# A change to a kernel

A Trainium2 kernel in Tile. Each change is traced through the code before it is run; then its result is given, and at the end why.

## The inputs

From the reference program:

~~~python
D_MODEL = 2048
BATCH = 1
SEQ = 256
DEPTH = 2
N_EVEN = (DEPTH + 1) // 2
N_ODD = DEPTH // 2
NORM_EPS = 1e-6
NEG_INF = -1e30
FORCE_SCORE = 1e30
TINY = 1e-30
D_A = D_MODEL
A_DK = 128
A_HEADS = D_A // 128
A_DV = D_A // A_HEADS
A_QK = A_HEADS * A_DK
A_CHUNK = 64
D_B = D_MODEL
B_HEADS = 16
B_DH = D_B // B_HEADS
B_KV = 4
B_HPG = B_HEADS // B_KV
B_KVW = B_KV * B_DH
CMP_LEN = 32
CMP_STRIDE = 16
SEL_LEN = 64
SEL_TOPK = 16
WIN = 512
WIN_QB = 128
SEL_QB = 32
D_RNN = 2560
RG_BLOCKS = 10
RG_BS = D_RNN // RG_BLOCKS
CONV_W = 4
RG_C = 8.0
EVEN_SIZES = (A_QK, A_QK, D_A, D_A, D_B, B_KVW, B_KVW, B_KVW, B_KVW, B_KVW, B_KVW, 3 * B_HEADS, D_B)
EVEN_IN = sum(EVEN_SIZES)
EVEN_SPLIT_AT = tuple(int(v) for v in np.cumsum(EVEN_SIZES)[:-1])
EVEN_MIX = D_A + D_B
kernel_name = "hybrid_hgrn2_nsa_rglru_trunk"
_first_inputs = setup_inputs
_narrow_inputs = setup_inputs
~~~

The reference program's inputs, by name, type and shape:

~~~text
x: float32 [1, 256, 2048]
norm_w: float32 [2, 2048]
final_norm_w: float32 [2048]
even_w_in: float32 [1, 2048, 15408]
even_w_out: float32 [1, 4096, 2048]
hgrn_lb_logits: float32 [1, 2048]
hgrn_norm_w: float32 [1, 2048]
cmp_pe_k: float32 [1, 32, 128]
cmp_w1_k: float32 [1, 4096, 128]
cmp_w2_k: float32 [1, 128, 128]
cmp_pe_v: float32 [1, 32, 128]
cmp_w1_v: float32 [1, 4096, 128]
cmp_w2_v: float32 [1, 128, 128]
odd_w_in: float32 [1, 2048, 5120]
odd_w_out: float32 [1, 2560, 2048]
rg_conv_w: float32 [1, 4, 2560]
rg_conv_b: float32 [1, 2560]
rg_w_a: float32 [1, 10, 256, 256]
rg_b_a: float32 [1, 2560]
rg_w_i: float32 [1, 10, 256, 256]
rg_b_i: float32 [1, 2560]
rg_lambda: float32 [1, 2560]
~~~

## The kernel

This version passes the check below.

~~~python
from contextlib import ExitStack, nullcontext
import numpy as np
import concourse.bass as bass
import concourse.tile as tile
from concourse import mybir
from concourse._compat import with_exitstack
F32 = mybir.dt.float32
F32R = mybir.dt.float32r
U8 = mybir.dt.uint8
AF = mybir.ActivationFunctionType
ALU = mybir.AluOpType
AX = mybir.AxisListType
PSUM = bass.MemoryType.PSUM
P = 128
T = 256
D = 2048
KT = D // P
UC = 256
KC = 4
EPS = 1e-6
WARM = 4
NEG = -1e30
TINY = 1e-30
HEADS = 16
SLOPES = [2.0 ** (-8.0 * (i + 1) / HEADS) for i in range(HEADS)]
SCALE = 128 ** -0.5
RNT = 20
AHEAD = 600
V_NW0, V_NW1, V_FW, V_LB, V_GAIN = 0, 16, 32, 48, 64
V_CW, V_CB, V_BA, V_BI, V_LAM = 80, 160, 180, 200, 220
V_PEK, V_PEV = 240, 272
NV = 304
C_ID, C_D0, C_D1, C_ROW, C_HEAD, NCONST = 0, 128, 400, 928, 929, 931
def shape_constants():
    c = np.zeros((P, NCONST), np.float32)
    i = np.arange(P)
    c[:, C_ID:C_ID + P] = np.eye(P)
    def follows(w, d):
        n = 4 if d else 2
        t = i[(i // w) % n >= max(d, 1)]
        return ((i[:, None] // (n * w) == t[None, :] // (n * w)) & (i[:, None] // w == t[None, :] // w - max(d, 1)))
    m = np.zeros((P, 4, 192), np.float32)
    m[:, 0, :64] = follows(1, 0)
    for r, w in ((1, 2), (2, 8)):
        m[:, r] = np.concatenate([follows(w, d) for d in (1, 2, 3)], axis=1)
    m[:, 3, :64] = follows(32, 0)
    ends = np.arange(16) * 16 + 31
    def dist(t, s):
        d = (t[:, None] - s[None, :]).astype(np.float32)
        return np.where(d >= 0, -d, np.float32(NEG))
    cmp0, cmp1 = dist(i, ends), dist(i + P, ends)
    cmp0[:, 15] = cmp1[:, 15] = NEG
    cmp0[:31] = 0.0
    near, far = dist(i, i), dist(i + P, i)
    c[:, C_D0:C_D0 + 272] = np.concatenate([cmp0, near, near], 1)
    c[:, C_D1:C_D1 + 528] = np.concatenate([cmp1, far, far, near, near], 1)
    c[:, C_ROW] = i >= 31
    for h in range(2):
        c[:, C_HEAD + h] = i // 16 % 2 == h
    return c, m
@with_exitstack
def trunk_kernel(ctx: ExitStack, tc: tile.TileContext, x, vecs, consts, blocks, w_in, w_vg, w_out,
                 w1, w2, o_in, o_gate, o_out, out):
    nc = tc.nc
    V, S, TE = nc.vector, nc.scalar, nc.tensor
    ctx.enter_context(tc.manual_schedule(engines={mybir.EngineType.PE}))
    cst = ctx.enter_context(tc.tile_pool(name="cst", bufs=1))
    raw = ctx.enter_context(tc.tile_pool(name="raw", bufs=4))
    spl = ctx.enter_context(tc.tile_pool(name="spl", bufs=3))
    acc = ctx.enter_context(tc.tile_pool(name="acc", bufs=2, space=PSUM))
    sd = ctx.enter_context(tc.tile_pool(name="sd", bufs=4, space=PSUM))
    def bank():
        return sd.tile([P, 512], F32, name="sb")
    vec = cst.tile([P, NV], F32, name="vec")
    con = cst.tile([P, NCONST], F32, name="con")
    w2_sb = cst.tile([P, 2, P], F32, name="w2_sb")
    hx = cst.tile([P, KT, 2, T], F32R, name="hx")
    rB = cst.tile([P, T], F32, name="rB")
    rT = cst.tile([P, 2], F32, name="rT")
    ssum = cst.tile([P, 2, T], F32, name="ssum")
    ones = cst.tile([P, P], F32, name="ones")
    eps = cst.tile([P, 1], F32, name="eps")
    V.memset(ones, 1.0)
    V.memset(eps, EPS)
    ident = con[:, C_ID:C_ID + P]
    def vcol(base, n=1):
        return vec[:, base:base + n]
    beside = []
    def start(chain):
        beside.append([chain, 0])
        advance(beside[-1])
    def advance(entry):
        try:
            entry[1] = next(entry[0])
        except StopIteration:
            beside.remove(entry)
    def tick():
        for entry in list(beside):
            entry[1] -= 1
            if entry[1] <= 0:
                advance(entry)
    def drain():
        while beside:
            tick()
    def split(dst_h, dst_l, src):
        S.copy(dst_h, src)
        V.tensor_tensor(dst_l, src, dst_h, op=ALU.subtract)
    def chunk(src, cols=KC * UC, pool=spl):
        r = raw.tile([P, KC * UC], F32, name="wr")
        nc.sync.dma_start(r[:, :cols] if len(src.shape) == 2 else
                          r[:, :cols].rearrange("p (k c) -> p k c", k=src.shape[1]), src)
        w = pool.tile([P, 2, KC * UC], F32R, name="w")
        with tc.high_priority(offset=AHEAD):
            split(w[:, 0, :cols], w[:, 1, :cols], r[:, :cols])
        return w
    def mm3(o, ah, al, bh, bl, start, stop):
        TE.matmul(o, ah, bh, start=start, stop=False, skip_group_check=True)
        TE.matmul(o, ah, bl, start=False, stop=False, skip_group_check=True)
        TE.matmul(o, al, bh, start=False, stop=stop, skip_group_check=True)
    def mm2(o, a, b, start, stop):
        TE.matmul(o, a[:, 0], b, start=start, stop=False, skip_group_check=True)
        TE.matmul(o[:, 0], a[:, 1], b[:, 0], start=False, stop=stop, skip_group_check=True)
    def unit_chunks(ps, srcs, act, cs, tok=False):
        last = len(srcs) - 1
        for c in cs:
            w = first_chunk.pop() if first_chunk else chunk(srcs[c])
            for n in range(2):
                for k in range(KC):
                    a = act(c * KC + k)
                    ns = slice(n * P, n * P + P)
                    wk = w[:, :, k * UC:(k + 1) * UC]
                    first, final = c == 0 and k == 0 and ps not in begun, c == last and k == KC - 1
                    if tok:
                        mm2(ps[:, n], a[:, :, ns], wk, first, final)
                    else:
                        mm2(ps[:, n], wk[:, :, ns], a, first, final)
            tick()
    def unit(srcs, act, tok=False):
        ps = acc.tile([P, 2, 2, T], F32, name="ps")
        unit_chunks(ps, srcs, act, range(len(srcs)), tok)
        return ps
    def two_units(srcs, act):
        pss = [acc.tile([P, 2, 2, T], F32, name="ps") for _ in srcs]
        n = len(srcs[0])
        for cs in (range(n - 1), (n - 1,)):
            for ps, s in zip(pss, srcs):
                unit_chunks(ps, s, act, cs)
        return pss
    def normed(dst, ps, pool, name="sg"):
        t = pool.tile([P, 2, T], F32, name=name)
        S.copy(t, ps[:, :, 1])
        V.tensor_tensor(dst, ps[:, :, 0], t, op=ALU.add)
        V.tensor_tensor(dst, dst, rB2(), op=ALU.mult)
    def normed_tok(dst, ps, pool, name="sg"):
        t = pool.tile([P, 2, UC], F32, name=name)
        for j in range(2):
            S.activation(t[:, j], ps[:, j, 1], AF.Copy, scale=rT[:, j:j + 1])
            V.scalar_tensor_tensor(dst[:, j], ps[:, j, 0], rT[:, j:j + 1], t[:, j], op0=ALU.mult, op1=ALU.add)
    def scaled_split(k, src, wcol):
        S.activation(hx[:, k, 0], src, AF.Copy, scale=wcol)
        V.scalar_tensor_tensor(hx[:, k, 1], src, wcol, hx[:, k, 0], op0=ALU.mult, op1=ALU.subtract)
    x_in = []
    def x_tile(pieces=1):
        c, n = len(x_in), KC // pieces
        xt = x0.tile([P, KC, T], F32, name="xt", bufs=4)
        x_in.append(xt)
        for i in range(0, KC, n):
            nc.sync.dma_start(xt[:, i:i + n], x[:, c * KC + i:c * KC + i + n])
            with tc.high_priority(offset=AHEAD):
                for j in range(i, i + n):
                    scaled_split(c * KC + j, xt[:, j], vcol(V_NW0 + c * KC + j))
            yield
    def begin(src, pieces):
        r = raw.tile([P, KC * UC], F32, name="wr")
        w = spl.tile([P, 2, KC * UC], F32R, name="w")
        n = KC * UC // pieces
        xs = x_tile(pieces)
        for i in range(pieces):
            cs = slice(i * n, (i + 1) * n)
            nc.sync.dma_start(r[:, cs], src[:, cs])
            with tc.high_priority(offset=AHEAD):
                split(w[:, 0, cs], w[:, 1, cs], r[:, cs])
            next(xs)
        first_chunk.append(w)
    first_chunk, begun = [], []
    def h_act(k):
        if k // KC >= len(x_in):
            next(x_tile())
        return hx[:, k]
    def unit_gate():
        ps = acc.tile([P, 2, 512], F32, name="ps")
        cols = UC + 48
        for k0 in range(0, KT, 3):
            n = min(3, KT - k0)
            w = chunk(w_vg[k0:k0 + n].rearrange("k p c -> p k c"), n * cols)
            for j in range(2):
                for k in range(n):
                    a = h_act(k0 + k)
                    ws = slice(k * cols, (k + 1) * cols)
                    ts = slice(j * P, (j + 1) * P)
                    mm3(ps[:, j, :cols], a[:, 0, ts], a[:, 1, ts], w[:, 0, ws], w[:, 1, ws],
                        k0 + k == 0, k0 + k == KT - 1)
            tick()
        return ps
    def even_unit(u, tok=False):
        u -= u > 46
        srcs = [w_in[u, c] for c in range(KT // KC)]
        return unit(srcs, h_act, tok)
    def rB2(n=2):
        return rB.unsqueeze(1).broadcast_to([P, n, T])
    def rms_scale(also_tokens):
        ps = bank()
        for i in range(1 if also_tokens else 2):
            TE.matmul(ps[:, :T], ones, ssum[:, i], start=(i == 0), stop=(also_tokens or i == 1))
        S.activation(rB, ps[:, :T], AF.Sqrt, bias=eps, scale=1.0 / D)
        V.reciprocal(rB, rB)
        if also_tokens:
            p2 = bank()
            for j in range(2):
                TE.matmul(p2[:, 2 * j:2 * j + 2], ssum[:, 0, j * P:(j + 1) * P], ones[:, 0:2],
                          start=(j == 0), stop=(j == 1), skip_group_check=True)
            S.activation(rT, p2.rearrange("p (a b) -> p a b", b=2)[:, 0:2, 0], AF.Sqrt, bias=eps, scale=1.0 / D)
            V.reciprocal(rT, rT)
    def layer_0_scale():
        part = x0.tile([P, 4, T], F32, name="part")
        for c, xt in enumerate(x_in):
            sq = x0.tile([P, KC, T], F32, name="sq", bufs=2)
            S.activation(sq, xt, AF.Square)
            V.tensor_reduce(part[:, c], sq.rearrange("p k t -> p t k"), axis=AX.X, op=ALU.add)
        V.tensor_tensor(part[:, 0:2], part[:, 0:2], part[:, 2:4], op=ALU.add)
        V.tensor_tensor(ssum[:, 0], part[:, 0], part[:, 1], op=ALU.add)
        yield 2
        rms_scale(True)
    nc.sync.dma_start(vec, vecs)
    tc.swap_default_side()
    yp = tc.alloc_tile_pool(name="yp", bufs=10)
    kv = tc.alloc_tile_pool(name="kv", bufs=1)
    tc.swap_default_side()
    x0 = tc.alloc_tile_pool(name="x0", bufs=1)
    def gated(pool, ps, name="tmp"):
        g = pool.tile([P, 2, T], F32, name=name)
        normed(g, ps, pool)
        s = pool.tile([P, 2, T], F32, name="sg")
        S.activation(s, g, AF.Tanh, scale=0.5)
        V.scalar_tensor_tensor(g, s, 1.0, g, op0=ALU.add, op1=ALU.mult)
        return g
    KH = kv.tile([P, 4, 528], F32R, name="KH")
    KL = kv.tile([P, 4, 528], F32R, name="KL")
    VH = kv.tile([P, 2, 2, 512], F32R, name="VH")
    VL = kv.tile([P, 2, 2, 512], F32R, name="VL")
    CV = kv.tile([96, 4, P], F32R, name="CV")
    gates = kv.tile([P, 2, 48], F32, name="gates")
    begin(w_in[40, 0], 2)
    kc_ps = [acc.tile([P, 2, 2, T], F32, name="ps") for _ in range(2)]
    zeros = cst.tile([P, 512], F32, name="zeros")
    V.memset(zeros, 0.0)
    for n in range(WARM):
        TE.matmul(kc_ps[n // 2][:, n % 2].rearrange("p a t -> p (a t)"), ones, zeros, start=True, stop=True,
                  skip_group_check=True)
    begun.extend(kc_ps)
    for c in range(KT // KC):
        for u in range(2):
            unit_chunks(kc_ps[u], [w_in[40 + u, i] for i in range(KT // KC)], h_act, (c,))
            if (c, u) == (2, 0):
                h_act(12)
        if c == 2:
            start(layer_0_scale())
    drain()
    x0.release()
    tc.swap_default_side()
    cm = tc.alloc_tile_pool(name="cm", bufs=2)
    nc.sync.dma_start(w2_sb, w2)
    kcs = []
    for which, vpe in ((0, V_PEK), (1, V_PEV)):
        kc = cm.tile([P, 66, 16], F32, name="kc")
        V.tensor_copy(kc[:, 64:66], vcol(vpe, 32).rearrange("p (a b) -> p a b", b=16))
        for u in range(2):
            ps = kc_ps[u] if which == 0 else even_unit(42 + u)
            normed(kc[:, 32 * u:32 * u + 32].rearrange("p (g m) b -> p g (m b)", g=2), ps, cm)
        kcs.append(kc)
    nc.sync.dma_start(con, consts)
    masks = cst.tile([P, 4, 192], U8, name="masks")
    lb = cst.tile([P, KT], F32, name="lb")
    lb1 = cst.tile([P, KT], F32, name="lb1")
    mk = cm.tile([P, 4, 192], F32, name="mk", bufs=1)
    nc.sync.dma_start(mk, blocks)
    V.tensor_copy(masks, mk)
    e = cm.tile([P, KT], F32, name="e", bufs=1)
    z = cm.tile([P, KT], F32, name="z", bufs=1)
    V.tensor_tensor(e, vcol(V_LB, 16), vcol(V_LB, 16), op=ALU.subtract)
    S.activation(e, e, AF.Exp)
    V.reciprocal(z, e)
    V.tensor_tensor(e, e, z, op=ALU.mult)
    V.tensor_tensor(lb, e, e, op=ALU.subtract)
    V.tensor_scalar(lb1, lb, -1.0, 1.0, op0=ALU.mult, op1=ALU.add)
    lam = vcol(V_LAM, RNT)
    ab = cm.tile([P, RNT], F32, name="ab", bufs=1)
    ex = cm.tile([P, RNT], F32, name="ex", bufs=1)
    zz = cm.tile([P, RNT], F32, name="zz", bufs=1)
    z2 = cm.tile([P, RNT], F32, name="z2", bufs=1)
    po = cm.tile([P, RNT], F32, name="po", bufs=1)
    cpos = cst.tile([P, RNT], F32, name="cpos")
    cneg = cst.tile([P, RNT], F32, name="cneg")
    V.tensor_scalar(ab, lam, -1.0, None, op0=ALU.mult)
    V.tensor_tensor(ab, ab, lam, op=ALU.max)
    S.activation(ex, ab, AF.Exp, scale=-1.0)
    V.tensor_scalar(z2, ex, 2.0, None, op0=ALU.add)
    V.reciprocal(z2, z2)
    V.tensor_tensor(zz, ex, z2, op=ALU.mult)
    V.tensor_tensor(z2, zz, zz, op=ALU.mult)
    V.memset(po, 1.0 / 19.0)
    for n in range(17, 0, -2):
        V.tensor_tensor(po, po, z2, op=ALU.mult)
        V.tensor_scalar(po, po, 1.0 / n, None, op0=ALU.add)
    V.tensor_tensor(po, po, zz, op=ALU.mult)
    V.tensor_scalar(ab, lam, -1.0, 0.0, op0=ALU.mult, op1=ALU.max)
    V.scalar_tensor_tensor(ab, po, 2.0, ab, op0=ALU.mult, op1=ALU.add)
    V.tensor_scalar(cpos, ab, 8.0, None, op0=ALU.mult)
    V.tensor_scalar(cneg, ab, -8.0, None, op0=ALU.mult)
    def compress(which, kc):
        pc = bank()
        for c in range(4):
            r = cm.tile([P, KC * UC], F32, name="w1", bufs=2)
            nc.sync.dma_start(r, w1[which, c])
            for i in range(8):
                b = 8 * c + i
                TE.matmul(pc[:, 66 * (b // 16):66 * (b // 16) + 66], r[:, i * P:(i + 1) * P], kc[:, :, b % 16],
                          start=(b == 0), stop=(b == 31), skip_group_check=True)
            yield 1
        ts = cm.tile([P, 2, 66], F32, name="cs", bufs=1)
        S.copy(ts, pc[:, :132].rearrange("p (a b) -> p a b", a=2))
        bias = cm.tile([P, 1], F32, name="cb", bufs=1)
        V.tensor_tensor(bias, ts[:, 0, 64:65], ts[:, 1, 65:66], op=ALU.add)
        hp = cm.tile([P, 4, 16], F32, name="hp", bufs=1)
        sg = cm.tile([P, 4, 16], F32, name="hs", bufs=1)
        V.memset(hp, 0.0)
        V.tensor_tensor(hp[:, :, 0:15], ts[:, 0, 0:64].rearrange("p (g m) -> p g m", g=4)[:, :, 0:15],
                        ts[:, 1, 0:64].rearrange("p (g m) -> p g m", g=4)[:, :, 1:16], op=ALU.add)
        V.tensor_scalar(hp[:, :, 0:15], hp[:, :, 0:15], bias, None, op0=ALU.add)
        S.activation(sg, hp, AF.Sigmoid)
        V.tensor_tensor(hp, hp, sg, op=ALU.mult)
        yield 2
        pc = bank()
        if which == 0:
            TE.matmul(pc[:, :64], w2_sb[:, 0], hp.rearrange("p g m -> p (g m)"), start=True, stop=True)
            cv = cm.tile([P, 4, 16], F32, name="cv", bufs=1)
            S.copy(cv, pc[:, :64].rearrange("p (g m) -> p g m", g=4))
            split(KH[:, :, 0:16], KL[:, :, 0:16], cv)
        else:
            hp6 = cm.tile([P, 4, 6, 16], F32, name="hp6", bufs=1)
            V.tensor_copy(hp6, hp.unsqueeze(2).broadcast_to([P, 4, 6, 16]))
            for g in range(4):
                TE.matmul(pc[:96, g * P:g * P + P], hp6[:, g].rearrange("p a m -> p (a m)"), w2_sb[:, 1],
                          start=(g == 0), stop=(g == 3), skip_group_check=True)
            cw = cm.tile([96, 4, P], F32, name="cw", bufs=1)
            S.copy(cw, pc[:96].rearrange("p (g d) -> p g d", g=4))
            S.copy(CV, cw)
            V.tensor_tensor(CV[64:96], cw[64:96], CV[64:96], op=ALU.subtract)
    start(compress(0, kcs[0]))
    for br, u0 in ((0, 44), (1, 48)):
        for u in range(2):
            ps = even_unit(u0 + u)
            t = cm.tile([P, 2, T], F32, name="tmp")
            normed(t, ps, cm)
            tv = t.rearrange("p g (b s) -> p g b s", b=2)
            def dst(k):
                return k[:, 2 * u:2 * u + 2, 16:528].rearrange("p g (b r s) -> p g b r s", b=2, r=2)[:, :, :, br]
            split(dst(KH), dst(KL), tv)
        if br == 0:
            start(compress(1, kcs[1]))
    for br, u0 in ((0, 46), (1, 50)):
        for u in range(2):
            t = cm.tile([P, 2, UC], F32, name="tmp")
            if br == 0 and u == 0:
                ps = unit_gate()
                for j in range(2):
                    S.activation(t[:, j], ps[:, j, :UC], AF.Copy, scale=rT[:, j:j + 1])
                    S.activation(gates[:, j], ps[:, j, UC:UC + 48], AF.Sigmoid, scale=rT[:, j:j + 1])
                V.tensor_scalar(gates, gates, 0.5, None, op0=ALU.mult)
            else:
                normed_tok(t, even_unit(u0 + u, tok=True), cm)
            split(VH[:, br, :, u * UC:(u + 1) * UC], VL[:, br, :, u * UC:(u + 1) * UC], t)
    drain()
    cm.release()
    at = tc.alloc_tile_pool(name="at", bufs=2)
    tc.swap_default_side()
    def attention(p, qh, ql):
        g = p // 2
        probs = []
        pc = at.tile([P, 2, 3, 2, 16], F32, name="pc")
        yield 2 + (p == 7)
        for j in range(2):
            nk = 272 if j == 0 else 528
            dd = con[:, C_D0:C_D0 + 272] if j == 0 else con[:, C_D1:C_D1 + 528]
            pr = at.tile([P, 2, nk], F32, name=f"pr{j}")
            mx = at.tile([P, 2, 3], F32, name="mx")
            zs = at.tile([P, 2, 3], F32, name="zs")
            def branch(h, br):
                return (pr[:, h, 0:16] if br == 0 else
                        pr[:, h, 16:nk].rearrange("p (b r s) -> p b r s", r=2, s=P)[:, :, br - 1])
            for h in range(2):
                qs = slice(j * P, (j + 1) * P)
                c0 = 0
                for wdt in ((272,) if j == 0 else (272, 256)):
                    ps = bank()
                    ks = slice(c0, c0 + wdt)
                    mm3(ps[:, :wdt], qh[:, h, qs], ql[:, h, qs], KH[:, g, ks], KL[:, g, ks], True, True)
                    V.scalar_tensor_tensor(pr[:, h, ks], dd[:, ks], SLOPES[2 * p + h] / SCALE, ps[:, :wdt],
                                           op0=ALU.mult, op1=ALU.add)
                    c0 += wdt
                V.tensor_reduce(mx[:, h, 1:3], pr[:, h, 16:nk].rearrange("p (b r s) -> p r b s", r=2, s=P),
                                axis=AX.XY, op=ALU.max)
                if j == 1 and h == 0:
                    yield 1
            V.tensor_reduce(mx[:, :, 0], pr[:, :, 0:16], axis=AX.X, op=ALU.max)
            V.tensor_scalar(mx, mx, -SCALE, None, op0=ALU.mult)
            for h in range(2):
                for br in range(3):
                    S.activation(branch(h, br), branch(h, br), AF.Exp, bias=mx[:, h, br:br + 1], scale=SCALE,
                                 accum_out=zs[:, h, br:br + 1])
            V.reciprocal(zs, zs)
            V.tensor_tensor(zs, zs, gates[:, j, 6 * p:6 * p + 6].rearrange("p (h b) -> p h b", h=2), op=ALU.mult)
            if j == 0:
                V.tensor_tensor(zs[:, :, 0], zs[:, :, 0],
                                con[:, C_ROW:C_ROW + 1].broadcast_to([P, 2]), op=ALU.mult)
            for h in range(2):
                V.tensor_scalar(pc[:, j, :, h], branch(h, 0).unsqueeze(1).broadcast_to([P, 3, 16]), zs[:, h, 0:1], None,
                                op0=ALU.mult)
                for br in range(1, 3):
                    V.tensor_scalar(branch(h, br), branch(h, br), zs[:, h, br:br + 1], None, op0=ALU.mult)
            probs.append(pr)
            yield 1 + j
        vs = slice(g * P, g * P + P)
        todo = []
        for j, pr in enumerate(probs):
            tiles = [(br, b) for br in range(2) for b in range(j + 1)]
            parts = []
            for b0 in range(0, len(tiles), 2):
                pt = bank()
                for i, (br, b) in enumerate(tiles[b0:b0 + 2]):
                    c0 = 16 + b * 256 + br * P
                    for h in range(2):
                        TE.transpose(pt[:, 256 * i + P * h:256 * i + P * h + P], pr[:, h, c0:c0 + P], ident)
                th = at.tile([P, 512], F32R, name="th")
                tl = at.tile([P, 512], F32R, name="tl")
                split(th, tl, pt)
                for i, (br, b) in enumerate(tiles[b0:b0 + 2]):
                    hs_ = slice(256 * i, 256 * i + 256)
                    parts.append((VH[:, br, b, vs], VL[:, br, b, vs], th[:, hs_], tl[:, hs_]))
            todo.append(parts)
            if j == 1:
                pt = bank()
                for i in range(2):
                    TE.transpose(pt[:96, i * P:i * P + P], pc[:, i].rearrange("p a h m -> p (a h m)"), ident)
                ct = at.tile([96, 2, 2, P], F32R, name="ct")
                for h in range(2):
                    src = pt[:96, 0:T].rearrange("p (j t) -> p j t", j=2)
                    hm = con[:96, C_HEAD + h:C_HEAD + h + 1]
                    S.activation(ct[:, :, h], src, AF.Copy, scale=hm)
                    V.scalar_tensor_tensor(ct[32:64, :, h], src[32:64], hm[32:64], ct[32:64, :, h],
                                           op0=ALU.mult, op1=ALU.subtract)
            yield 3 - j
        po = bank()
        for j, parts in enumerate(todo):
            for n, part in enumerate(parts):
                mm3(po[:, 256 * j:256 * j + 256], *part, j == 0 and n == 0, False)
            if j == 1:
                TE.matmul(po, CV[:, g], ct.rearrange("p j h t -> p (j h t)"), start=False, stop=True,
                          skip_group_check=True)
            yield 1
        y = at.tile([P, 2, T], F32, name="tmp")
        V.tensor_tensor(y.rearrange("p h (j t) -> p j h t", j=2), po.rearrange("p (j h t) -> p j h t", j=2, h=2),
                        sils[p].rearrange("p h (j t) -> p j h t", j=2), op=ALU.mult)
        yB.append(y_parts(y))
    def y_parts(y):
        yx = yp.tile([P, 2, 2, T], F32R, name="yx")
        split(yx[:, :, 0], yx[:, :, 1], y)
        return yx
    def hgrn_products(p):
        return (lambda: even_unit(8 + p)), (lambda: even_unit(p)), (lambda: even_unit(16 + p, tok=True))
    def query(p):
        ps = even_unit(32 + p)
        t = at.tile([P, 2, T], F32, name="tmp")
        normed(t, ps, at)
        qh = at.tile([P, 2, T], F32R, name="qh")
        ql = at.tile([P, 2, T], F32R, name="ql")
        split(qh, ql, t)
        start(attention(p, qh, ql))
    def gate(p):
        sils.append(gated(at, even_unit(52 + p), "sil"))
    yB, yA, sils = [], [], []
    for p in range(7):
        query(p)
        if p < 6:
            gate(p)
    query(7)
    gate(6)
    gate(7)
    first = list(hgrn_products(0))
    first[:2] = [lambda ps=f(): ps for f in first[:2]]
    drain()
    at.release()
    kv.release()
    tc.swap_default_side()
    X1 = tc.alloc_tile_pool(name="X1", bufs=1)
    tc.swap_default_side()
    x1 = X1.tile([P, KT, T], F32, name="x1")
    def y_act(ys):
        return lambda k: ys[k // 2][:, k % 2]
    def out_proj_b():
        for u in range(8):
            us = slice(2 * u, 2 * u + 2)
            xr = hg.tile([P, 2, T], F32, name="tmp")
            nc.sync.dma_start(xr, x[:, us])
            ps = unit([w_out[u, 4 + c] for c in range(4)], y_act(yB))
            V.tensor_tensor(x1[:, us], ps[:, :, 0], xr, op=ALU.add)
            V.tensor_tensor(x1[:, us], ps[:, :, 1], x1[:, us], op=ALU.add)
    hg = tc.alloc_tile_pool(name="hg", bufs=2)
    def hgrn_pair(p, ps_f, ps_q, ps_v):
        ps = ps_f()
        g = hg.tile([P, 2, T], F32, name="tmp")
        normed(g, ps, hg)
        f = hg.tile([P, 4, P], F32, name="f")
        k = hg.tile([P, 4, P], F32, name="k")
        f2 = f.rearrange("p (h j) t -> p h (j t)", h=2)
        k2 = k.rearrange("p (h j) t -> p h (j t)", h=2)
        S.activation(f2, g, AF.Sigmoid)
        S.activation(k2, g, AF.Sigmoid, scale=-1.0)
        for h in range(2):
            c = slice(2 * p + h, 2 * p + h + 1)
            V.tensor_scalar(f2[:, h], f2[:, h], lb1[:, c], lb[:, c], op0=ALU.mult, op1=ALU.add)
            V.tensor_scalar(k2[:, h], k2[:, h], lb1[:, c], None, op0=ALU.mult)
        V.tensor_scalar(f, f, TINY, None, op0=ALU.max)
        ps = ps_q()
        g = hg.tile([P, 2, T], F32, name="tmp")
        normed(g, ps, hg)
        s = hg.tile([P, 2, T], F32, name="sg")
        S.activation(s, g, AF.Sigmoid)
        q = hg.tile([P, 4, 192], F32, name="q")
        V.tensor_tensor(q[:, :, 0:P], g.rearrange("p h (j t) -> p (h j) t", t=P),
                        s.rearrange("p h (j t) -> p (h j) t", t=P), op=ALU.mult)
        v = hg.tile([P, 2, UC], F32, name="v")
        start(hgrn(p, q, f, k, v))
        normed_tok(v, ps_v(), hg)
    def hgrn(p, q, f, k, v):
        def halves(t, w):
            return t.rearrange("p j (n a w) -> p (j n) a w", a=2, w=w)
        qe = q[:, :, 0:P].rearrange("p j (n a) -> p j n a", a=2)
        fe = f.rearrange("p j (n a) -> p j n a", a=2)
        qo = q[:, :, P:192]
        qg = hg.tile([P, 4, P], F32, name="qg")
        kg = hg.tile([P, 4, P], F32, name="kg")
        qge = qg.rearrange("p j (n a) -> p j n a", a=2)
        kge = kg.rearrange("p j (n a) -> p j n a", a=2)
        ke = k.rearrange("p j (n a) -> p j n a", a=2)
        V.tensor_tensor(qo, qe[:, :, :, 1], fe[:, :, :, 1], op=ALU.mult)
        V.tensor_tensor(qge[:, :, :, 0], qe[:, :, :, 0], fe[:, :, :, 0], op=ALU.mult)
        V.tensor_tensor(qge[:, :, :, 1], qo, fe[:, :, :, 0], op=ALU.mult)
        V.tensor_tensor(kge[:, :, :, 0], ke[:, :, :, 0], fe[:, :, :, 1], op=ALU.mult)
        V.tensor_copy(kge[:, :, :, 1], ke[:, :, :, 1])
        gend = hg.tile([P, 4 * 64], F32, name="g2")
        V.tensor_tensor(gend.rearrange("p (j n) -> p j n", j=4), fe[:, :, :, 0], fe[:, :, :, 1], op=ALU.mult)
        att = hg.tile([P, 4, P], F32, name="att")
        yield 3
        odd = att.rearrange("p j (n a) -> p j n a", a=2)[:, :, :, 1]
        for b in range(2):
            ps = bank()
            for i in range(2):
                j = 2 * b + i
                TE.matmul(ps[:, 192 * i:192 * i + 192], k[:, j], q[:, j], start=(i == 0), stop=(i == 1),
                          skip_group_check=True)
            pv = ps[:, :384].rearrange("p (j c) -> p j c", j=2)
            V.tensor_tensor(att[:, 2 * b:2 * b + 2], pv[:, :, 0:P],
                            ident.unsqueeze(1).broadcast_to([P, 2, P]), op=ALU.mult)
            V.copy_predicated(odd[:, 2 * b:2 * b + 2], masks[:, 0, 0:64].unsqueeze(1).broadcast_to([P, 2, 64]),
                              pv[:, :, P:192])
        def grow(w, gend):
            nb = 4 * P // (2 * w)
            gp = gend.rearrange("p (n a) -> p n a", a=2)
            qv, kv_ = halves(qg, w), halves(kg, w)
            V.tensor_tensor(qv[:, :, 1], qv[:, :, 1], gp[:, :, 0:1].broadcast_to([P, nb, w]), op=ALU.mult)
            V.tensor_tensor(kv_[:, :, 0], kv_[:, :, 0], gp[:, :, 1:2].broadcast_to([P, nb, w]), op=ALU.mult)
            if w < 64:
                g2 = hg.tile([P, nb], F32, name=f"g{2 * w}", bufs=1)
                V.tensor_tensor(g2, gp[:, :, 0], gp[:, :, 1], op=ALU.mult)
                return g2
        for m, w in ((1, 2), (2, 8)):
            n = P // (4 * w)
            qx = hg.tile([P, 4, 192], F32, name="qx")
            x1_ = qx[:, :, 0:96].rearrange("p j (n c) -> p j n c", n=n)
            x2_ = qx[:, :, 96:160].rearrange("p j (n c) -> p j n c", n=n)
            x3_ = qx[:, :, 160:192].rearrange("p j (n c) -> p j n c", n=n)
            qv = qg.rearrange("p j (n c) -> p j n c", n=n)
            kv_ = kg.rearrange("p j (n c) -> p j n c", n=n)
            gv = gend.rearrange("p (j n a) -> p j n a", j=4, a=4)
            def q_(b):
                return qv[:, :, :, b * w:b * w + w]
            def k_(b):
                return kv_[:, :, :, b * w:b * w + w]
            def g_(b):
                return gv[:, :, :, b:b + 1].broadcast_to([P, 4, n, w])
            S.copy(x1_, qv[:, :, :, w:])
            V.tensor_tensor(x2_[:, :, :, 0:w], q_(2), g_(1), op=ALU.mult)
            V.tensor_tensor(x2_[:, :, :, w:], q_(3), g_(2), op=ALU.mult)
            V.tensor_tensor(x3_, x2_[:, :, :, w:], g_(1), op=ALU.mult)
            yield 1
            pss = []
            for h in range(2):
                ps = bank()
                for i in range(2):
                    TE.matmul(ps[:P - w, 192 * i:192 * i + 192], kg[:, 2 * h + i, 0:P - w], qx[:, 2 * h + i],
                              start=(i == 0), stop=(i == 1), skip_group_check=True)
                pss.append(ps)
            V.tensor_tensor(q_(1), q_(1), g_(0), op=ALU.mult)
            V.tensor_tensor(q_(2), x2_[:, :, :, 0:w], g_(0), op=ALU.mult)
            V.tensor_tensor(q_(3), x3_, g_(0), op=ALU.mult)
            g2 = hg.tile([P, 3, 4 * n], F32, name=f"g{w}")
            gf = gend.rearrange("p (n a) -> p n a", a=4)
            V.tensor_tensor(g2[:, 0], gf[:, :, 2], gf[:, :, 3], op=ALU.mult)
            V.tensor_tensor(g2[:, 1], gf[:, :, 1], g2[:, 0], op=ALU.mult)
            V.tensor_tensor(g2[:, 2], gf[:, :, 0], g2[:, 1], op=ALU.mult)
            V.tensor_tensor(k_(2), k_(2), g_(3), op=ALU.mult)
            for b in range(2):
                gb = g2[:, 1 - b].rearrange("p (j n) -> p j n", j=4).unsqueeze(3).broadcast_to([P, 4, n, w])
                V.tensor_tensor(k_(b), k_(b), gb, op=ALU.mult)
            gend = g2[:, 2]
            s1 = P - w
            for h in range(2):
                av = att[:s1, 2 * h:2 * h + 2].rearrange("p j (n c) -> p j n c", n=n)
                pv = pss[h][:s1, 0:384].rearrange("p (j c) -> p j c", j=2)
                c0 = 0
                for d in range(1, 4):
                    cols = 32 * (4 - d)
                    V.copy_predicated(av[:, :, :, d * w:],
                                      masks[:s1, m, c0:c0 + cols].rearrange("p (n c) -> p n c", n=n).unsqueeze(1)
                                      .broadcast_to([s1, 2, n, cols // n]),
                                      pv[:, :, c0:c0 + cols].rearrange("p j (n c) -> p j n c", n=n))
                    c0 += cols
            if w == 2:
                yield 1
        yield 1
        ps = bank()
        w = 32
        for j in range(4):
            TE.matmul(ps[:P - w, 64 * j:64 * j + 64], kg[:, j, 0:P - w],
                      qg[:, j].rearrange("p (n a w) -> p n a w", a=2, w=w)[:, :, 1],
                      start=(j == 0), stop=(j == 3), skip_group_check=True)
        gend = grow(w, gend)
        V.copy_predicated(att[:P - w].rearrange("p j (n a w) -> p j n a w", a=2, w=w)[:, :, :, 1],
                          masks[:P - w, 3, 0:64].rearrange("p (n w) -> p n w", w=w).unsqueeze(1)
                          .broadcast_to([P - w, 4, 2, w]),
                          ps[:P - w, 0:256].rearrange("p (j n w) -> p j n w", j=4, w=w))
        yield 1
        ps = bank()
        for j in range(4):
            TE.matmul(ps[:64, 64 * j:64 * j + 64], kg[:, j, 0:64], qg[:, j, 64:128],
                      start=(j == 0), stop=(j == 3), skip_group_check=True)
        S.copy(att[:64, :, 64:128], ps[:64, :256].rearrange("p (j c) -> p j c", j=4))
        grow(64, gend)
        yield 1
        ps = bank()
        for h in range(2):
            TE.matmul(ps[:, P * h:P * h + P], kg[:, 2 * h], qg[:, 2 * h + 1], start=(h == 0), stop=(h == 1),
                      skip_group_check=True)
        far = hg.tile([P, 2, P], F32, name="far", bufs=1)
        S.copy(far, ps[:, :256].rearrange("p (h c) -> p h c", h=2))
        yield 1
        po = bank()
        for h in range(2):
            vs = slice(h * P, h * P + P)
            o0 = po[:, 256 * h:256 * h + P]
            o1 = po[:, 256 * h + P:256 * h + 2 * P]
            TE.matmul(o0, att[:, 2 * h], v[:, 0, vs], start=(h == 0), stop=True, skip_group_check=True)
            TE.matmul(o1, att[:, 2 * h + 1], v[:, 1, vs], start=False, stop=False, skip_group_check=True)
            TE.matmul(o1, far[:, h], v[:, 0, vs], start=False, stop=True, skip_group_check=True)
        pov = po.rearrange("p (j d) -> p j d", d=P)
        o2 = hg.tile([P, 4, P], F32, name="wk")
        m = hg.tile([P, 4], F32, name="m")
        S.activation(o2, pov, AF.Square)
        V.tensor_reduce(m, o2, axis=AX.X, op=ALU.add)
        S.activation(m, m, AF.Sqrt, bias=eps, scale=1.0 / P)
        V.reciprocal(m, m)
        on = hg.tile([P, 4, P], F32, name="wk")
        V.tensor_tensor(on, pov, m.unsqueeze(2).broadcast_to([P, 4, P]), op=ALU.mult)
        yield 3
        pt = bank()
        for j in range(4):
            TE.transpose(pt[:, P * j:P * j + P], on[:, j], ident)
        ot = yp.tile([P, 2, T], F32, name="yx")
        for h in range(2):
            S.activation(ot[:, h], pt[:, T * h:T * h + T], AF.Copy, scale=vcol(V_GAIN + 2 * p + h))
        ots.append(ot)
    ots = []
    for p in range(8):
        hgrn_pair(p, *(first if p == 0 else hgrn_products(p)))
        if p == 1:
            out_proj_b()
    for p in range(8):
        g = gated(hg, even_unit(24 + p))
        V.scalar_tensor_tensor(g, g, 0.5, ots[p], op0=ALU.mult, op1=ALU.mult)
        yA.append(y_parts(g))
    hg.release()
    def add_squares(u, pool):
        s = pool.tile([P, 2, T], F32, name="sg")
        S.activation(ssum if u == 0 else s, x1[:, 2 * u:2 * u + 2], AF.Square)
        if u:
            V.tensor_tensor(ssum, ssum, s, op=ALU.add)
    at = tc.alloc_tile_pool(name="od", bufs=2)
    for u in range(8):
        ps = unit([w_out[u, c] for c in range(4)], y_act(yA))
        us = slice(2 * u, 2 * u + 2)
        for i in range(2):
            V.tensor_tensor(x1[:, us], ps[:, :, i], x1[:, us], op=ALU.add)
        for k in (2 * u, 2 * u + 1):
            scaled_split(k, x1[:, k], vcol(V_NW1 + k))
        add_squares(u, at)
    def layer_1_scale():
        yield 3
        rms_scale(False)
    start(layer_1_scale())
    hs = []
    def rg_block(n, ps):
        xp = at.tile([P, 2, T + 3], F32, name="xp")
        V.memset(xp[:, :, 0:3], 0.0)
        normed(xp[:, :, 3:], ps, at)
        xc = at.tile([P, 2, T], F32, name="xc")
        for i in range(2):
            c = 2 * n + i
            V.tensor_scalar(xc[:, i], xp[:, i, 3:], vcol(V_CW + 60 + c), vcol(V_CB + c), op0=ALU.mult, op1=ALU.add)
            for j in range(3):
                V.scalar_tensor_tensor(xc[:, i], xp[:, i, j:j + T], vcol(V_CW + 20 * j + c), xc[:, i],
                                       op0=ALU.mult, op1=ALU.add)
        ch = at.tile([P, 2, T], F32R, name="xch")
        cl = at.tile([P, 2, T], F32R, name="xcl")
        split(ch, cl, xc)
        w = chunk(o_gate[n], pool=at)
        yield 8
        r = at.tile([P, 2, T], F32, name="r")
        ig = at.tile([P, 2, T], F32, name="ig")
        for m, (dst, vb) in enumerate(((r, V_BA), (ig, V_BI))):
            pg = bank()
            for i in range(2):
                for k in range(2):
                    ws = slice(m * 512 + k * 256 + i * P, m * 512 + k * 256 + i * P + P)
                    mm3(pg[:, i * T:(i + 1) * T], w[:, 0, ws], w[:, 1, ws], ch[:, k], cl[:, k], i == 0 and k == 0, k == 1)
            for i in range(2):
                S.activation(dst[:, i], pg[:, i * T:(i + 1) * T], AF.Sigmoid, bias=vcol(vb + 2 * n + i))
        a = at.tile([P, 2, T], F32, name="a")
        for i in range(2):
            c = 2 * n + i
            S.activation(a[:, i], r[:, i], AF.Exp, scale=cneg[:, c:c + 1])
            S.activation(r[:, i], r[:, i], AF.Tanh, scale=cpos[:, c:c + 1])
        m = at.tile([P, 2, T], F32, name="m")
        S.activation(m, a, AF.Square)
        V.scalar_tensor_tensor(m, m, 1.0, r, op0=ALU.add, op1=ALU.mult)
        V.tensor_scalar(m, m, 0.0, None, op0=ALU.max)
        S.activation(m, m, AF.Sqrt)
        V.tensor_tensor(ig, ig, xc, op=ALU.mult)
        V.tensor_tensor(m, m, ig, op=ALU.mult)
        hr = at.tile([P, 2, T], F32, name="hr", bufs=4)
        for i in range(2):
            V.tensor_tensor_scan(hr[:, i], a[:, i], m[:, i], 0.0, op0=ALU.mult, op1=ALU.add)
        hs.append(hr)
    yO = []
    for m in range(12):
        if m < 10:
            start(rg_block(m, unit([o_in[m, c] for c in range(4)], h_act)))
        if m >= 2:
            n = m - 2
            g = gated(at, unit([o_in[10 + n, c] for c in range(4)], h_act))
            V.scalar_tensor_tensor(g, g, 0.5, hs[n], op0=ALU.mult, op1=ALU.mult)
            yO.append(y_parts(g))
    total = bank()
    def sum_squares(sq, first, final):
        TE.matmul(total[:, :T], ones, sq, start=first, stop=final)
    def all_but_last():
        V.tensor_tensor(ssum[:, 0], ssum[:, 0], ssum[:, 1], op=ALU.add)
        yield 2
        sum_squares(ssum[:, 0], True, False)
    for u in range(8):
        if u == 7:
            start(all_but_last())
        if u == 0:
            early = two_units([[o_out[v, c] for c in range(5)] for v in range(2)], y_act(yO))
        ps = early[u] if u < 2 else unit([o_out[u, c] for c in range(5)], y_act(yO))
        if u < 7:
            us = slice(2 * u, 2 * u + 2)
            for i in range(2):
                V.tensor_tensor(x1[:, us], ps[:, :, i], x1[:, us], op=ALU.add)
            add_squares(u, at)
        for n in range(2):
            k = 2 * u + n
            if u == 7:
                sq = at.tile([P, 2, T], F32, name="sg")
                for i in range(2):
                    V.tensor_tensor(x1[:, k], ps[:, n, i], x1[:, k], op=ALU.add)
                S.activation(sq[:, 0], x1[:, k], AF.Square)
                sum_squares(sq[:, 0], False, n == 1)
            V.tensor_scalar(x1[:, k], x1[:, k], vcol(V_FW + k), None, op0=ALU.mult)
    S.activation(rB, total[:, :T], AF.Sqrt, bias=eps, scale=1.0 / D)
    after = nullcontext()
    for j in range(2):
        ts = slice(j * P, (j + 1) * P)
        with after:
            V.reciprocal(rB[:, ts], rB[:, ts])
        for c in range(4):
            cs = slice(4 * c, 4 * c + 4)
            done = V.tensor_tensor(x1[:, cs, ts], x1[:, cs, ts], rB[:, ts].unsqueeze(1).broadcast_to([P, 4, P]),
                                   op=ALU.mult)
            nc.sync.dma_start(out[:, cs, ts], x1[:, cs, ts])
        after = tc.issue_after(done.ins)
    at.release()
    X1.release()
    yp.release()
def _units(w, kc=KC):
    k, c = w.shape
    w = w.reshape(k // (P * kc), kc, P, c // UC, UC)
    return np.ascontiguousarray(w.transpose(3, 0, 2, 1, 4)).reshape(c // UC, k // (P * kc), P, kc * UC)
def _cols(v):
    return np.asarray(v).reshape(-1, P).T
def layout(i):
    i = {k: np.asarray(v) for k, v in i.items()}
    wi = i["even_w_in"][0]
    consts, blocks = shape_constants()
    v0, g0 = 46 * UC, 52 * UC
    vecs = np.concatenate(
        [_cols(i["norm_w"][0]), _cols(i["norm_w"][1]), _cols(i["final_norm_w"]), _cols(i["hgrn_lb_logits"][0]),
         _cols(i["hgrn_norm_w"][0])] + [_cols(i["rg_conv_w"][0, j]) for j in range(4)] +
        [_cols(i["rg_conv_b"][0]), _cols(i["rg_b_a"][0]), _cols(i["rg_b_i"][0]), _cols(i["rg_lambda"][0]),
         i["cmp_pe_k"][0].T, i["cmp_pe_v"][0].T], axis=1)
    w1 = np.stack([i["cmp_w1_k"][0], i["cmp_w1_v"][0]]).reshape(2, 4, 8, P, P).transpose(0, 1, 3, 2, 4)
    gate = np.stack([i["rg_w_a"][0], i["rg_w_i"][0]], axis=1)
    gate = gate.reshape(10, 2, 2, P, 256).transpose(0, 3, 1, 2, 4).reshape(10, P, 1024)
    return {
        "x": i["x"][0].T.reshape(KT, P, T).transpose(1, 0, 2),
        "vecs": vecs,
        "consts": consts,
        "blocks": blocks,
        "w_in": _units(np.concatenate([wi[:, :v0], wi[:, v0 + UC:g0], wi[:, g0 + 48:]], axis=1)),
        "w_vg": np.concatenate([wi[:, v0:v0 + UC], wi[:, g0:g0 + 48]], axis=1).reshape(KT, P, UC + 48),
        "w_out": _units(i["even_w_out"][0]),
        "w1": w1.reshape(2, 4, P, 1024),
        "w2": np.stack([i["cmp_w2_k"][0], i["cmp_w2_v"][0]], axis=1),
        "o_in": _units(i["odd_w_in"][0]),
        "o_gate": gate,
        "o_out": _units(i["odd_w_out"][0]),
    }
def kernel(**inputs):
    import concourse.bacc as _bacc
    import concourse.tile as _tile
    from concourse import mybir as _mybir
    from concourse.bass_utils import run_bass_kernel_spmd as _run
    nc = _bacc.Bacc("TRN2", target_bir_lowering=False, num_devices=1)
    arrays, args = {}, []
    for name, a in layout(inputs).items():
        a = np.ascontiguousarray(a)
        arrays[f"in_{name}"] = a
        args.append(nc.dram_tensor(f"in_{name}", a.shape, _mybir.dt.from_np(a.dtype), kind="ExternalInput").ap())
    args.append(nc.dram_tensor("out_0", (P, KT, T), _mybir.dt.float32, kind="ExternalOutput").ap())
    with _tile.TileContext(nc) as tc:
        trunk_kernel(tc, *args)
    r = _run(nc, [arrays], core_ids=[0])
    got = np.asarray(r.results[0]["out_0"])
    return np.ascontiguousarray(got.transpose(1, 0, 2).reshape(D, T).T).reshape(1, T, D)
~~~

## The check

Each version is built for the chip and then run in the instruction-level simulator with its race detector on. The run must end, and the outputs must be finite and agree with the reference within bounds. A version can fail by a data race, a semaphore race, a deadlock, NaN or inf, wrong values, a read of memory that it has not written, or a refusal by the build. The simulator fills memory that was never written with NaN and refuses most reads of bytes that still belong to an earlier tile. Tile gives a tile its slot at its first write; tiles of one tag take their slots in the order in which the code first writes them, while other ready work may be reordered; a deadlock over slots is found when the kernel is built.

## Change 1, to the kernel above

~~~diff
--- before.py
+++ after.py
@@ -18,7 +18,7 @@
 UC = 256
 KC = 4
 EPS = 1e-6
-WARM = 4
+WARM = 6
 NEG = -1e30
 TINY = 1e-30
 HEADS = 16
@@ -250,12 +250,12 @@
     VL = kv.tile([P, 2, 2, 512], F32R, name="VL")
     CV = kv.tile([96, 4, P], F32R, name="CV")
     gates = kv.tile([P, 2, 48], F32, name="gates")
-    begin(w_in[40, 0], 2)
+    begin(w_in[40, 0], 4)
     kc_ps = [acc.tile([P, 2, 2, T], F32, name="ps") for _ in range(2)]
-    zeros = cst.tile([P, 512], F32, name="zeros")
+    zeros = cst.tile([P, 512], F32R, name="zeros")
     V.memset(zeros, 0.0)
     for n in range(WARM):
-        TE.matmul(kc_ps[n // 2][:, n % 2].rearrange("p a t -> p (a t)"), ones, zeros, start=True, stop=True,
+        TE.matmul(kc_ps[n // 2 % 2][:, n % 2].rearrange("p a t -> p (a t)"), zeros[:, :P], zeros, start=True, stop=True,
                   skip_group_check=True)
     begun.extend(kc_ps)
     for c in range(KT // KC):
~~~

### Trace

1. Inventory of the diff.
 - `WARM = 6` changes the trip count of the warm matmul loop.
 - `begin(w_in[40, 0], 4)` changes the slices of `wr`, `w`, `xt` and `hx` that are filled at the start.
 - `zeros` becomes F32R, still [128, 512] in pool `cst`, and is filled by `V.memset`.
 - The warm matmul takes `zeros[:, :P]` as stationary operand in place of `ones`, and indexes `kc_ps[n // 2 % 2]`.

2. Warm index. The expression groups as `(n // 2) % 2`. For n = 0..5 it gives 0, 0, 1, 1, 0, 0, and `n % 2` gives 0, 1, 0, 1, 0, 1. A `ps` tile is 2*2*256*4 = 4096 bytes, two banks, and `[:, n % 2]` is 512 fp32, one bank. Trips 4 and 5 rewrite the two banks of `kc_ps[0]`. The list has two entries and no index reaches 2, so nothing is out of bounds.

3. Do the repeated writes disturb the accumulation? `begun.extend(kc_ps)` makes `first` False, so the real products run with start False and depend on the warm state. Each warm matmul has `start=True`, covers all 512 columns and has M = 128, covering all four quadrants. The Trainium skill's PSUM page says that such a write clears the bits of the bank and then sets those it writes. Trips 4 and 5 come before `unit_chunks` on TensorE, where matmuls complete in program order. The banks hold 0*0 = 0 with bits set, and the products add onto zero. Values stay right.

4. First chunk with four pieces. In `begin`, n = 1024 // 4 = 256, with slices 0:256, 256:512, 512:768 and 768:1024, which cover `r` and both halves of `w`. In `x_tile(4)`, n = 4 // 4 = 1. The trips load `xt[:, 0:1]` from `x[:, 0:1]`, up to `xt[:, 3:4]` from `x[:, 3:4]`. Each calls `scaled_split` for one j, so `hx[:, 0..3]` is complete after four `next(xs)` calls. The generator has exactly four yields, so no StopIteration occurs.

5. Does a later caller see a partial tile? `x_in.append(xt)` happens once, at the first `next`. `h_act(4)` finds 4 // 4 = 1 >= 1 and makes the second tile with pieces = 1. `layer_0_scale` reads all of `x_in[0]`, written by four DMAs whose dependencies Tile tracks. The slot count of `xt`, four, is still met by four tiles. Nothing is left unwritten.

6. Space and first writes. `zeros` is 2048 bytes per partition in either dtype. The memset covers all 512 columns, so `zeros[:, :P]` is written under that name before TensorE reads it. `ones` is still used as F32 in `rms_scale` and `sum_squares`, unchanged.

7. Operand pairing at the matmul. Both operands are now F32R, with 128 stationary columns and 512 moving, and the output is one fp32 bank. This is the pairing that `mm2` and `mm3` use. Had `ones` stayed as the stationary operand, the two dtypes would differ; the diff avoids that.

8. The producer of the F32R bytes. Every other F32R tile here is written by a copy, activation or arithmetic instruction that converts its result: `S.copy(dst_h, src)`, `V.tensor_tensor(dst_l, ...)`, `S.activation(hx[:, k, 0], ...)`. The other memsets, on `ones`, `eps`, `po`, `hp` and `xp`, all go to F32 tiles. `V.memset(zeros, 0.0)` is thus the only fill with an F32R output. Is that dtype legal for it? A memset has no source stream to convert and takes its constant in the output's dtype. F32R is a matmul operand format that arithmetic outputs may round into. The Trainium skill gives zero memsets over bf16, fp8 and uint32 and does not say that F32R is accepted. The suspicion stays open on the printed lines, and it concerns an instruction emitted unconditionally.

9. Weighing. Indices, accumulation bits, piecewise loads, slots and ordering all close with the lines above. The one remaining place is the memset of a float32r tile, which would be met while the kernel is built, before any data moves. No line proves the refusal, so the forecast is held loosely: a build refusal of the F32R memset is somewhat more likely than a pass. If the builder accepts it, the zeros are exact and steps 3 to 5 carry the version through.

Verdict before the run: the build refuses it (chance of passing: 42 in 100).

### Result

The version was refused by the build.

~~~text
AssertionError: memset: ap has dtype dt.float32r, which MEMSET cannot write (the compiler back end fails NEFF generation with NCC_IXCG864, an ISA check); memset a float32 bitcast of the access pattern instead, ap.bitcast(dt.float32), which fills it with the constant's float32 bits (a float32r matmul truncates the low 12 mantissa bits of whatever the tile holds)
  line 861, in kernel: trunk_kernel(tc, *args)
  line 256, in trunk_kernel: V.memset(zeros, 0.0)
~~~

## Trying a fix

Step 8 already named this fault: the message's `dt.float32r` at line 256 is the dtype of `V.memset(zeros, 0.0)`, which MEMSET cannot write. The repair can fill the same bytes through a float32 view, as the message puts it. The other printed memsets go to F32 tiles.

~~~diff
--- before.py
+++ after.py
@@ -254,5 +254,5 @@
     kc_ps = [acc.tile([P, 2, 2, T], F32, name="ps") for _ in range(2)]
     zeros = cst.tile([P, 512], F32R, name="zeros")
-    V.memset(zeros, 0.0)
+    V.memset(zeros[:, :].bitcast(F32), 0.0)
     for n in range(WARM):
         TE.matmul(kc_ps[n // 2 % 2][:, n % 2].rearrange("p a t -> p (a t)"), zeros[:, :P], zeros, start=True, stop=True,
~~~

The memset now sees a float32 access pattern over all 512 columns, and float32 0.0 is all zero bits, which truncation leaves at zero. `zeros` stays F32R for both matmul operands, with 2048 bytes per partition as before. The new risk is that the dependency or written-bytes tracking of the tile does not follow the bitcast view, or that a later check wants an F32R producer. The message recommends this form, so a pass is likely. Chance of passing: 88 in 100.

The patched version passed the check.

The run confirms the fault and the patch; the patched version was not run on a chip. The patch cures the fault: the memset writes float32 and adds no order, and nothing of the change is given up, four pieces and six warm matmuls included. No run tested those two parts alone. Another place, which no run tried, would be `zeros` kept F32, with both operands of the warm matmul bitcast to F32R.

## Why change 1 failed

The deciding rule comes from the build's message: MEMSET cannot write float32r, while a float32 view of the same bytes may be filled. Before the change the memset line stood in the same words, but `zeros` was F32, and so was the stationary operand `ones`, so no memset of an F32R tile existed. The builder asserted before the warm loop was traced.

On a chip. The build refuses this version, so no program exists and nothing reaches a chip.

The trace in hindsight. The forecast was right. Step 8 decided it: it singled out `V.memset(zeros, 0.0)` as the fill with an F32R output. It left legality open, and step 9 leaned to the refusal as a guess held loosely; the message settles that doubt. The patched version keeps `WARM = 6`, the modulo index, the F32R pairing and the four pieces in `begin`, so its pass bears out what steps 2 to 5 and 7 concluded by reading, for all of these together.

To carry over. When a change retypes a tile to float32r for a matmul, check each instruction that fills the tile: the message says that MEMSET cannot write float32r, while a float32 bitcast of the same tile can be filled.
